# A change to a kernel

A Trainium2 kernel in raw Bass. Each change is traced through the code before it is run; then its result is given, and at the end why.

## The inputs

From the reference program:

~~~python
D_MODEL = 1024
BATCH = 1
SEQ = 512
DEPTH = 1
N_META = 16
D_CONV_GRP = D_MODEL
CONV_WIDTH = 3
CONV_HEADS = 8
SSD_HEADS = 16
SSD_HEAD_DIM = 64
D_SSD = SSD_HEADS * SSD_HEAD_DIM
SSD_GROUPS = 4
D_STATE = 128
SSD_CONV = 4
CHUNK = 128
D_MIX = D_CONV_GRP + D_SSD
SSD_XBC = D_SSD + 2 * SSD_GROUPS * D_STATE
D_IN_PROJ = 3 * D_CONV_GRP + D_SSD + SSD_XBC + SSD_HEADS
N_EXPERTS = 32
TOP_K = 4
D_FF = D_MODEL
SWIGLU_ALPHA = 1.702
SWIGLU_LIMIT = 7.0
MOE_BLOCK = 128
EPS = 1e-5
kernel_name = "hymba_conv_ssd_moe_layer"
_drawn_inputs = setup_inputs
def setup_inputs(seed: int = 0) -> dict:
    key = jax.random.key(seed)
    ks = jax.random.split(key, 24)
    f32 = jnp.float32
    nrm = lambda k, shp, s: jax.random.normal(k, shp, f32) * s
    dt = jnp.exp(jax.random.uniform(ks[9], (DEPTH, SSD_HEADS), f32)
                 * (jnp.log(0.1) - jnp.log(0.001)) + jnp.log(0.001))
    return {
        "x": nrm(ks[0], (BATCH, SEQ, D_MODEL), 1.0),
        "meta_tokens": nrm(ks[1], (N_META, D_MODEL), 1.0),
        "norm_mix_w": 1.0 + nrm(ks[2], (DEPTH, D_MODEL), 0.02),
        "w_in": nrm(ks[3], (DEPTH, D_MODEL, D_IN_PROJ), D_MODEL ** -0.5),
        "conv_short_w": nrm(ks[4], (DEPTH, CONV_WIDTH, D_CONV_GRP), CONV_WIDTH ** -0.5),
        "conv_norm_w": 1.0 + nrm(ks[5], (DEPTH, D_CONV_GRP), 0.02),
        "ssd_conv_w": nrm(ks[6], (DEPTH, SSD_CONV, SSD_XBC), SSD_CONV ** -0.5),
        "ssd_conv_b": nrm(ks[7], (DEPTH, SSD_XBC), 0.01),
        "ssd_dt_bias": dt + jnp.log(-jnp.expm1(-dt)),
        "ssd_a_log": jnp.log(jax.random.uniform(ks[8], (DEPTH, SSD_HEADS), f32, 1.0, 16.0)),
        "ssd_d": 1.0 + nrm(ks[10], (DEPTH, SSD_HEADS), 0.1),
        "ssd_norm_w": 1.0 + nrm(ks[11], (DEPTH, D_SSD), 0.02),
        "w_out": nrm(ks[12], (DEPTH, D_MIX, D_MODEL), D_MIX ** -0.5),
        "norm_ffn_w": 1.0 + nrm(ks[13], (DEPTH, D_MODEL), 0.02),
        "router_w": nrm(ks[14], (DEPTH, D_MODEL, N_EXPERTS), D_MODEL ** -0.5),
        "router_b": nrm(ks[15], (DEPTH, N_EXPERTS), 0.01),
        "w_gate_up": nrm(ks[16], (DEPTH, N_EXPERTS, D_MODEL, 2 * D_FF), D_MODEL ** -0.5),
        "b_gate_up": nrm(ks[17], (DEPTH, N_EXPERTS, 2 * D_FF), 0.01),
        "w_down": nrm(ks[18], (DEPTH, N_EXPERTS, D_FF, D_MODEL), D_FF ** -0.5),
        "b_down": nrm(ks[19], (DEPTH, N_EXPERTS, D_MODEL), 0.01),
        "norm_final_w": 1.0 + nrm(ks[20], (D_MODEL,), 0.02),
    }
def setup_inputs(seed=0):
    import zlib
    import numpy as np
    out = dict(_drawn_inputs(seed))
    spreads = {}
    factors = {'b_gate_up': 8.0, 'b_down': 8.0, 'norm_final_w': 2.946}
    for name, (base, spread) in spreads.items():
        noise = np.random.default_rng([zlib.crc32(name.encode()), seed]).standard_normal(out[name].shape)
        drawn = base * np.exp(spread * noise) if base else spread * noise
        out[name] = __import__('jax').numpy.asarray(drawn.astype(out[name].dtype))
    for name, factor in factors.items():
        out[name] = (out[name] * factor).astype(out[name].dtype)
    return out
~~~

## The kernel

This version passes the check below. Parts that the changes do not touch are left out, as marked.

~~~python
from contextlib import ExitStack
import numpy as np
import concourse.bass as bass
from concourse import mybir
F32 = mybir.dt.float32
F32R = mybir.dt.float32r
BF16 = mybir.dt.bfloat16
I32 = mybir.dt.int32
U32 = mybir.dt.uint32
ALU = mybir.AluOpType
ACT = mybir.ActivationFunctionType
AX_X = mybir.AxisListType.X
ds = bass.ds
P = 128
D = 1024
KC = D // P
META = 16
SEQ = 512
LEN = META + SEQ
TT = SEQ // P
# ... lines 21 to 24 left out
EXPERTS, TOPK = 32, 4
EPS = 1e-5
ALPHA, LIMIT = 1.702, 7.0
BLOCK = 96
# ... lines 29 to 35 stand in the diff
LANES, LANE = 4, 32
GRANULES = BLOCK // LANE
QUARTER = D // LANES
FF_HALF = 512
FF_LANE = FF_HALF // LANES
# ... lines 41 to 51 left out
class Steps:
    def __init__(self, eng, sem):
        self.eng, self.sem, self.before, self.n = eng, sem, 0, 0
    def done(self, ins):
        ins.then_inc(self.sem, 1)
        self.n += 1
    def settled(self):
        self.eng.wait_ge(self.sem, self.before + self.n)
    def enter(self, i, per):
        self.start, self.per = self.before + self.n, per
        self.before, self.n = i * per + self.start, 0
    def leave(self, times):
        assert self.n == self.per, (self.n, self.per)
        self.before, self.n = self.start + self.per * times, 0
def build(nc, xT_d, xrow_d, par_d, wdt_d, win_d, wout_d, rows_d, rw_d, rb_d, moe_d, bgu_d, bd_d, out_d):
    ctx = ExitStack()
    with ctx:
        def sem(name):
            return ctx.enter_context(nc.semaphore(name))
        def sb(name, shape, dt=F32):
            return ctx.enter_context(nc.sbuf_tensor(name, shape, dt))
        acs_d = nc.dram_tensor("acs_scratch", [TT, HEADS, P], F32).ap()
# ... lines 74 to 80 stand in the diff
        with nc.sbuf_tensor("reg_vcs", [P, (2 + 2 * KC) * SEQ], F32) as reg_vcs:
            pass
        moe_f = sb("moe_f", [P, (2 + 2 * KC) * SEQ])
# ... lines 84 to 89 left out
        reg_x = sb("reg_x", [P, 2 * D])
        reg_b = sb("reg_b", [P, 2 * D])
        reg_tq = sb("reg_tq", [P, 2 * 532 + 2 * LEN])
        reg_t, reg_q = reg_tq[:, 0:2 * 532], reg_tq[:, 2 * 532:]
        def slot(s):
            return ring[:, s * PIECE:(s + 1) * PIECE] if s < SLOTS else ring2[:, (s - SLOTS) * PIECE:(s - SLOTS + 1) * PIECE]
        def view(region, at, *shape):
            n = int(np.prod(shape))
            v = region[:, at:at + n]
            if len(shape) == 2:
                v = v.rearrange("p (a b) -> p a b", a=shape[0])
            if len(shape) == 3:
                v = v.rearrange("p (a b c) -> p a b c", a=shape[0], b=shape[1])
            return v
# ... lines 104 to 109 left out
        xdt = view(reg_x, 0, HEADS, HD)
        xw = view(reg_x, D, HEADS, HD)
        b_tok = view(reg_b, 0, GROUPS, P)
        cb_m = view(reg_b, 512, GROUPS, P)
        state = view(reg_b, D, HEADS, HD)
# ... lines 115 to 122 left out
        score = view(ring, 4 * PIECE, HEADS, P)
        acs_b = view(ring, 5 * PIECE, HEADS, P)
        pk, t1, t2, t3 = (view(reg_cs, LEN * (KC + n), LEN) for n in range(4))
        pad_tile = view(reg_cs, LEN * (KC + 4), EXPERTS * CAPACITY * 2 // P).bitcast(I32)
        h2 = view(late_a, 0, TT, D)
        w_ffn, w_fin = view(reg_k, 0, D), view(reg_k, D, D)
        x_res = view(reg_x, 0, 2, D)
        n2b = view(reg_b, 0, 2, D)
        n2T = view(reg_v, 0, KC, P)
        junk = view(late_a, 5824, D)
        onehot = view(late_a, 4096, TT * TOPK, EXPERTS)
        posb = view(late_a, 4608, TT, EXPERTS)
        picked = view(late_a, 4736, TOPK, EXPERTS)
        logit = view(late_a, 4864, EXPERTS)
        flag = view(late_a, 4928, EXPERTS, BLOCKS_MAX - 1)
        cum = view(late_a, 5120, EXPERTS * (BLOCKS_MAX - 1))
        hit = view(late_a, 5312, EXPERTS * (BLOCKS_MAX - 1))
        hit2 = view(late_a, 5504, EXPERTS * (BLOCKS_MAX - 1))
        gm = view(late_a, 5696, TT, EXPERTS)
        b_down = view(reg_x, 0, D)
        gT = view(late_a, 6848, TT, P)
        xg = view(moe_f, 5120, GRANULES, QUARTER)
        y_sb = view(moe_f, 1024, GRANULES, QUARTER)
        xT = view(moe_f, 1792, KC, BLOCK)
# ... lines 147 to 153 stand in the diff
        dtk = sb("dtk", [P, (TT + 1) * 80])
        dec = sb("dec", [P, HEADS])
# ... lines 156 to 170 left out
        top_i = sb("top_i", [P, 8], U32)
        top_f = sb("top_f", [P, 8])
        gates = sb("gates", [P, TT * TOPK])
        small = sb("small", [P, 8])
        cnt = sb("cnt", [P, EXPERTS])
        pos_f = sb("pos_f", [P, TT * TOPK])
        pos_i = sb("pos_i", [P, TT * TOPK], U32)
        val = sb("val", [P, TT * TOPK * 2], I32)
        more_f = sb("more_f", [P, 4])
        more_i = sb("more_i", [P, 4], I32)
        blocks = sb("blocks", [P, 2 * LIST + 6], I32)
# ... lines 182 to 188 stand in the diff
        w_in = [sem(f"w_in{s}") for s in range(PIECES)]
        consts = sem("consts")
# ... lines 191 to 208 left out
        x_res_in, out_done, h2_ready, h2_ss, n2_ready, n2_out = (
            [sem("x_res_in0"), sem("x_res_in1")], sem("out_done"), sem("h2_ready"), sem("h2_ss"), sem("n2_ready"),
# ... lines 211 to 216 left out
        idx_in, idx_moved, x_in, xT_ready, lane_ready = (
            sem("idx_in"), sem("idx_moved"), sem("x_in"), sem("xT_ready"), sem("lane_ready"))
        bias_in, up_raw, bias_ready = sem("bias_in"), sem("up_raw"), sem("bias_ready")
# ... lines 220 to 231 stand in the diff
        A_TILES, A_ITER = 4, XBC_TILES // 4
        B_TILES, B_USES = 6, 8
# ... lines 234 to 237 left out
        FREE_C = 1 + XBC_TILES // 2 + 4 * TT
        FREE0 = 1 + XBC_TILES // 2
# ... lines 240 to 245 stand in the diff
        def pair(k, hf, n):
            return bank[:, 2 * (k % 2) + hf, 0:n]
# ... lines 248 to 251 left out
        def _(sp):
# ... lines 253 to 261 left out
            def hold(sem, value):
                sp.wait_ge(sem, value)
                sp.sem_inc(sp_passed, 1)
            with sp.Fori(1, A_ITER) as i:
                for s in range(2):
                    hold(wl_ready, i * A_TILES - 1 + s)
                    sp.dma_start(slot(s)[:, 0:KC * 256], win_d[ds(2 * i + s, 1)]).then_inc(w_in[s], 16)
            def second(i, waits):
                for s in range(3):
                    if waits:
                        hold(wl_ready, WT_B + (i * B_TILES - B_TILES) + 4 + s)
# ... lines 273 to 293 left out
            def wout(r, s):
                sp.dma_start(slot(s)[:, 0:2 * D], wout_d[r]).then_inc(w_in[s], 16)
# ... lines 296 to 306 left out
                wout(r, WOUT_SLOT[r])
            sp.wait_ge(tile_done, TD_C + KC)
# ... lines 309 to 314 stand in the diff
                    sp.dma_start(x_res[:, m % 2, :], xrow_d[(m + 2) * P:(m + 3) * P, :]).then_inc(x_res_in[m % 2], 16)
                if m == 2:
                    for n in range(8):
                        sp.wait_ge(wout_used, 4 + n + 1)
                        if n < 2:
                            wout(n, n)
                        else:
                            q = n % SLOTS
                            sp.dma_start(slot(q), moe_d[0, q]).then_inc(w_in[q], 16)
            sp.dma_start(bias, bgu_d).then_inc(bias_in, 16)
            sp.wait_ge(list_ready, 1)
            sp.dma_start(list_d, more_i[0:EXPERTS, 0:2]).then_inc(list_out, 16)
            sp.wait_ge(list_out, 16)
            sp.dma_start(blocks[0:1, 2 * EXPERTS:2 * LIST],
                         list_d.rearrange("(o q) t -> o (q t)", o=1)).then_inc(list_in, 16)
            def pieces(j, e):
                for q in range(PIECES):
                    hold(piece_used, j * PIECES + (q + 1 - PIECES))
# ... lines 333 to 336 left out
            n_blocks = sp.value_load(blocks[0:1, 2 * LIST + 4:2 * LIST + 5], min_val=EXPERTS, max_val=LIST - 1)
            with sp.If(n_blocks > EXPERTS):
                with sp.Fori(EXPERTS, n_blocks) as j:
                    e = sp.value_load(blocks[0:1, ds(2 * j + 1, 1)], min_val=0, max_val=EXPERTS - 1)
                    pieces(j, e)
            hold(piece_used, n_blocks * PIECES)
# ... lines 343 to 357 stand in the diff
            sp.wait_ge(out_out, 16 * TT)
        @block.gpsimd
        def _(pool):
            steps = Steps(pool, pool_steps)
            g = nc.gpsimd
            steps.done(g.memset(ones[:, :], 1.0))
            steps.done(g.memset(ident[:, :], 0.0))
# ... lines 365 to 371 stand in the diff
                            pattern=[[-1, P]], channel_multiplier=1).then_inc(consts, 1)
            g.affine_select(out=mask[:, :], in_=mask[:, :], compare_op=ALU.is_ge, fill=0.0, base=0,
                            pattern=[[1, P]], channel_multiplier=-1).then_inc(consts, 1)
            g.affine_select(out=lt_bf[:, :], in_=ones_bf[:, :], compare_op=ALU.is_gt, fill=0.0, base=0,
                            pattern=[[1, P]], channel_multiplier=-1).then_inc(consts, 1)
            for t, pattern, base in ((iota_e, [[1, EXPERTS]], 0), (iota_cap, [[CAPACITY, EXPERTS]], 0),
                                     (blk_base, [[CAPACITY, EXPERTS], [BLOCK, BLOCKS_MAX - 1]], BLOCK),
                                     (blk_expert, [[1, EXPERTS], [0, BLOCKS_MAX - 1]], 0)):
                g.iota(t[:, :], pattern=pattern, base=base, channel_multiplier=0,
                       allow_small_or_imprecise_dtypes=True).then_inc(consts, 1)
            g.iota(qcol[:, :], pattern=[[1, 1]], base=1, channel_multiplier=1,
# ... lines 383 to 389 stand in the diff
            pool.dma_start(table_d.rearrange("(p r) t -> p (r t)", p=P), pad_tile).then_inc(table_filled, 16)
            def hold(*waits):
                for sem, value in waits:
                    pool.wait_ge(sem, value)
                pool.sem_inc(pool_passed, 1)
            pool.wait_ge(xbc_ready, XBC_TILES)
            g.tensor_copy(chunk, xbc[:, :, META:META + P]).then_inc(chunk_ready, 1)
            with pool.Fori(1, TT) as i:
# ... lines 398 to 409 stand in the diff
                                         in_=val[:, 2 * c:2 * c + 2], in_offset=None).then_inc(table_out, 16)
            steps.settled()
            pool.wait_ge(table_out, 16 * TT * TOPK)
# ... lines 413 to 425 stand in the diff
                                         in_offset=bass.IndirectOffsetOnAxis(
                                             ap=idx_next[:, 2 * n:2 * n + 1].bitcast(U32), axis=0),
# ... lines 428 to 462 stand in the diff
            a = nc.scalar
            for c in range(KC):
# ... lines 465 to 471 left out
            for c in range(KC):
                act.wait_ge(norm_ready, c + 1)
                a.copy(n_hi[:, c, :], nT[:, c, :]).then_inc(nh_ready, 1)
            def split(n, done, s, t, here=None):
# ... lines 476 to 479 left out
                a.copy(w_hi[:, n % 2, :], slot(s)[:, t * KC * P:(t + 1) * KC * P]).then_inc(wh_ready, 1)
# ... lines 481 to 486 left out
            steps.settled()
# ... lines 488 to 510 left out
            a.copy(b_tok[0:META, :, :].rearrange("p g n -> p (g n)"), bank[0:META, 6, :]).then_inc(meta_b, 1)
            with act.Fori(0, TT) as i:
# ... lines 513 to 527 left out
                a.copy(b_tok.rearrange("p g n -> p (g n)"), bank[:, 6, :]).then_inc(b_ready, 1)
# ... lines 529 to 571 left out
            def root(m):
                act.wait_ge(h2_ready, m + 1)
                a.activation(junk, h2[:, m, :], ACT.Square, accum_out=small[:, m:m + 1]).then_inc(h2_ss, 1)
                act.wait_ge(rs_raw, GROUPS + 1 + m)
                a.activation(small[:, m:m + 1], small[:, m:m + 1], ACT.Sqrt).then_inc(rs_root, 1)
            def route(m):
                act.wait_ge(n2T_done, m + 1)
                act.wait_ge(logit_done, m)
                a.copy(n2T.rearrange("p c t -> p (c t)"),
                       bank[:, 2 * m:2 * m + 2, :].rearrange("p a b -> p (a b)")).then_inc(n2T_ready, 1)
                act.wait_ge(top_ready, m + 1)
                a.activation(gates[:, m * TOPK:(m + 1) * TOPK], top[:, 0:TOPK], ACT.Exp, bias=small[:, 4:5],
# ... lines 584 to 591 left out
            route(3)
            act.wait_ge(gmT_done, 1)
# ... lines 594 to 609 stand in the diff
                a.activation(junk, o_sb[m], ACT.Square, accum_out=small[:, m:m + 1]).then_inc(h2_ss, 1)
                act.wait_ge(o_ms, m + 1)
                a.activation(small[:, m:m + 1], small[:, m:m + 1], ACT.Sqrt).then_inc(rs_root, 1)
        @block.vector
        def _(dve):
# ... lines 615 to 617 left out
            def rooted(base=None):
                roots[0] += 1
                dve.wait_ge(rs_root, roots[0] if base is None else base)
# ... lines 621 to 623 left out
            for hf in range(2):
                v.tensor_scalar(t1[:, hf * HALF:(hf + 1) * HALF], pair(hf, 0, HALF), 1.0 / D, EPS, ALU.mult, ALU.add
                                ).then_inc(free[hf], 1)
            rooted()
            steps.done(v.reciprocal(t1, t1))
            steps.settled()
            dve.wait_ge(par_in, 32)
            for c in range(KC):
                v.scalar_tensor_tensor(nT[:, c, :], nT[:, c, :], col("norm_mix", c), t1, ALU.mult, ALU.mult
# ... lines 633 to 652 left out
            dve.wait_ge(consts, 1)
# ... lines 654 to 657 left out
            dve.wait_ge(consts, 2)
            for c in range(TT + 1):
                lo, hi = (0, META) if c == 0 else (META + (c - 1) * P, META + c * P)
                v.tensor_tensor_scan(t2[0:HEADS, lo:hi], ones[0:HEADS, 0:hi - lo], t1[0:HEADS, lo:hi], 0.0,
                                     ALU.mult, ALU.add).then_inc(acs_ready, 1)
            dve.wait_ge(wend_e, 5)
            v.tensor_tensor(pk[32:32 + HEADS, :], t3[0:HEADS, :], pk[0:HEADS, :], ALU.mult).then_inc(pk_ready, 1)
            v.tensor_copy(pk[64:64 + HEADS, :], t2[0:HEADS, :]).then_inc(pk_ready, 1)
            with dve.Fori(0, A_ITER) as i:
                steps.enter(i, 3 * A_TILES)
                for t in range(A_TILES):
# ... lines 669 to 671 left out
                    steps.done(v.tensor_scalar(conv_acc[:, 0:LEN], stage[:, 0:LEN], tap(0),
                                               par[:, ds(i * A_TILES + t + PAR["ssd_bias"], 1)], ALU.mult, ALU.add))
                    for k in range(1, 4):
                        steps.settled()
                        ins = v.scalar_tensor_tensor(conv_acc[:, 0:LEN], stage[:, k:k + LEN], tap(k),
                                                     conv_acc[:, 0:LEN], ALU.mult, ALU.add)
# ... lines 678 to 687 left out
            v.tensor_tensor(xw[0:META, :, :], bank[0:META, 4:6, :].rearrange("p a (h d) -> p (a h) d", d=HD),
                            dtk[0:META, 32:48].unsqueeze(2).to_broadcast([META, HEADS, HD]), ALU.mult).then_inc(meta_x, 1)
            dve.wait_ge(meta_done, 1)
# ... lines 691 to 697 stand in the diff
                steps.enter(i, 12)
                def freed(n):
# ... lines 700 to 706 left out
                def head_norms(i, gated=None):
# ... lines 708 to 712 left out
                    steps.settled()
                    for t in range(2):
                        yc = y_turns[:, ds(i * 2 + t, 1), :].rearrange("p o l -> p (o l)")
                        v.scalar_tensor_tensor(yc, yc, par[:, ds(i * 2 + (t + PAR["conv_norm"] - 2), 1)],
                                               sqb[:, t, 0:SEQ], ALU.mult, ALU.mult).then_inc(yc_ready, 1)
# ... lines 718 to 723 left out
                steps.done(v.tensor_tensor(cb_m, bank[:, 7, :].rearrange("p (g l) -> p g l", g=GROUPS),
                                           mask[:, :].unsqueeze(1).to_broadcast([P, GROUPS, P]), ALU.mult))
# ... lines 726 to 758 left out
                def gate_conv(k, t):
                    dve.wait_ge(tile_done, used(k))
                    steps.settled()
                    v.tensor_tensor(y_conv[:, ds(i * 2 + t, 1), :].rearrange("p o l -> p (o l)"), v_sb[:, t, :],
                                    pair(k, 0, SEQ), ALU.mult).then_inc(free[k % 2], 1)
# ... lines 764 to 776 left out
                v.tensor_tensor(state.rearrange("p h d -> p (h d)"), state.rearrange("p h d -> p (h d)"),
                                bank[:, 6:8, :].rearrange("p a b -> p (a b)"), ALU.add).then_inc(state_ready, 1)
# ... lines 779 to 789 left out
            def group_norm(g):
# ... lines 791 to 797 left out
                for t in range(2):
                    v.scalar_tensor_tensor(y_ssd[:, 2 * g + t, :], y_ssd[:, 2 * g + t, :], col("ssd_norm", 2 * g + t),
                                           sq[:, 0, 0:SEQ], ALU.mult, ALU.mult).then_inc(ys_ready, 1)
            dve.wait_ge(y_free, TT)
            for k in range(KC):
# ... lines 803 to 807 left out
                v.tensor_tensor(y_ssd[:, k, :], y_ssd[:, k, :], z_sb[:, k % 2, :], ALU.mult).then_inc(yz_ready, 1)
# ... lines 809 to 813 left out
            def residual(m):
                dve.wait_ge(out_done, m + 1)
                dve.wait_ge(x_res_in[m % 2], 16 * (m // 2 + 1))
                v.tensor_tensor(h2[:, m, :], x_res[:, m % 2, :], bank[:, 2 * m:2 * m + 2, :].rearrange("p a b -> p (a b)"),
                                ALU.add).then_inc(h2_ready, 1)
                dve.wait_ge(h2_ss, m + 1)
                v.tensor_scalar(small[:, m:m + 1], small[:, m:m + 1], 1.0 / D, EPS, ALU.mult, ALU.add).then_inc(rs_raw, 1)
                rooted()
                steps.done(v.reciprocal(small[:, m:m + 1], small[:, m:m + 1]))
                steps.settled()
# ... lines 824 to 827 left out
                v.scalar_tensor_tensor(n2b[:, m % 2, :], h2[:, m, :], small[:, m:m + 1], w_ffn, ALU.mult, ALU.mult
                                       ).then_inc(n2_ready, 1)
            def choose(m):
                dve.wait_ge(logit_done, m + 1)
                dve.wait_ge(router_in, 32)
                steps.done(v.tensor_tensor(logit, bank[:, 2 * m, 0:EXPERTS], rb[:, :], ALU.add))
                steps.settled()
                steps.done(v.max(top[:, :], logit))
                steps.settled()
                v.tensor_scalar(small[:, 4:5], top[:, 0:1], -1.0, None, ALU.mult).then_inc(top_ready, 1)
                steps.done(v.max_index(top_i[:, :], top[:, :], logit))
                steps.settled()
                steps.done(v.tensor_copy(top_f[:, :], top_i[:, :]))
                steps.settled()
                for k in range(TOPK):
                    ins = v.tensor_scalar(onehot[:, m * TOPK + k, :], iota_e[:, :], top_f[:, k:k + 1], None, ALU.is_equal)
                steps.done(ins)
                steps.settled()
                steps.done(v.tensor_reduce(logit, onehot[:, m * TOPK:(m + 1) * TOPK, :].rearrange("p k e -> p e k"),
                                           AX_X, ALU.add))
                steps.settled()
                v.tensor_copy(m_bf[:, m * EXPERTS:(m + 1) * EXPERTS], logit).then_inc(m_ready, 1)
                dve.wait_ge(gate_e, m + 1)
                steps.done(v.reciprocal(small[:, 6:7], small[:, 5:6]))
# ... lines 852 to 857 stand in the diff
                steps.settled()
                steps.done(v.tensor_tensor(picked, onehot[:, m * TOPK:(m + 1) * TOPK, :],
                                           posb[:, m, :].unsqueeze(1).to_broadcast([P, TOPK, EXPERTS]), ALU.mult))
                steps.settled()
                pm = pos_f[:, m * TOPK:(m + 1) * TOPK]
                steps.done(v.tensor_reduce(pm, picked, AX_X, ALU.add))
                steps.settled()
                v.tensor_copy(pos_i[:, m * TOPK:(m + 1) * TOPK], pm).then_inc(pos_ready, 1)
# ... lines 866 to 878 left out
            steps.settled()
# ... lines 880 to 882 left out
            steps.settled()
            flags = flag.rearrange("p e b -> p (e b)")
            steps.done(v.memset(hit, 1.0))
            steps.settled()
# ... lines 887 to 908 left out
            dve.sem_inc(gm_ready, 1)
            def x_transposed(n):
                dve.wait_ge(x_in, n * (16 * GRANULES))
                v.transpose(xT.rearrange("p b (g r) -> p g b r", g=GRANULES),
                            xg.rearrange("p g (b r) -> p g b r", r=LANE)).then_inc(xT_ready, 1)
            dve.sem_inc(gu_free, 2)
            dve.wait_ge(bias_in, 16)
            up_bias = bias.rearrange("p (n k b) -> p n k b", k=2, b=FF_BLOCKS)[:, :, 1, :]
            v.tensor_scalar(up_bias, up_bias, 1.0, None, ALU.add).then_inc(bias_ready, 1)
# ... lines 918 to 920 left out
            n_blocks = dve.value_load(blocks[0:1, 2 * LIST + 4:2 * LIST + 5], min_val=EXPERTS, max_val=LIST - 1)
            with dve.Fori(0, n_blocks) as j:
                e = dve.value_load(blocks[0:1, ds(2 * j + 1, 1)], min_val=0, max_val=EXPERTS - 1)
                def swiglu(h):
                    gu = bank[:, 2 * h:2 * h + 2, :].rearrange("p a b -> p (a b)")[:, 0:GRANULES * 2 * FF_LANE]
# ... lines 926 to 928 left out
                    dve.wait_ge(piece_used, j * PIECES + (4 * h + 4))
                    v.transpose(glu.rearrange("p b (g r) -> p g b r", g=GRANULES), gate).then_inc(gate_raw, 1)
                    dve.wait_ge(gate_raw, j * 2 + h + 1)
                    for b in range(FF_BLOCKS):
                        ins = v.tensor_scalar(glu[:, b, :], glu[:, b, :], bias_col(0, b), LIMIT, ALU.add, ALU.min)
                    ins.then_inc(glu_ready, 1)
                    v.transpose(up.rearrange("p b (g r) -> p g b r", g=GRANULES), lin).then_inc(gu_free, 1)
                    dve.wait_ge(gu_free, j * 2 + h + 3)
                    for b in range(FF_BLOCKS):
                        ins = v.tensor_scalar(up[:, b, :], up[:, b, :], bias_col(1, b), 1.0 - LIMIT, ALU.add, ALU.max)
# ... lines 939 to 941 left out
                    v.scalar_tensor_tensor(up, up, 1.0 + LIMIT, glu, ALU.min, ALU.mult).then_inc(lin_ready, 1)
                    dve.wait_ge(lin_ready, j * 2 + h + 1)
                    dve.wait_ge(sig_ready, j * 2 + h + 1)
                    v.tensor_tensor(act_h[h], up, sig, ALU.mult).then_inc(act_ready, 1)
# ... lines 946 to 971 stand in the diff
                v.tensor_scalar(small[:, m:m + 1], small[:, m:m + 1], 1.0 / D, EPS, ALU.mult, ALU.add).then_inc(o_ms, 1)
                if m + 1 < TT:
# ... lines 974 to 976 left out
                steps.settled()
                v.scalar_tensor_tensor(o_sb[m], o_sb[m], small[:, m:m + 1], w_fin, ALU.mult, ALU.mult
                                       ).then_inc(o_ready, 1)
        @block.tensor
        def _(pe):
            mm = nc.tensor.matmul
            def wtile(s, c, t):
                return slot(s)[:, (t * KC + c) * P:(t * KC + c + 1) * P]
            def mm3(out, n, c, first, width):
                for m, (w, x) in enumerate(((w_hi, n_hi), (w_hi, n_lo), (w_lo, n_hi))):
                    ins = mm(out, w[:, n % 2, c * P:(c + 1) * P], x[:, c, first:first + width],
                             start=c == 0 and m == 0, stop=c == KC - 1 and m == 2)
                return ins
            pe.wait_ge(consts, 2)
            for c in range(KC):
                pe.wait_ge(sq_ready, c + 1)
                for hf in range(2):
                    ins = mm(pair(hf, 0, HALF), ones[:, :], sqb[:, c % 2, hf * HALF:(hf + 1) * HALF],
# ... lines 995 to 997 left out
            for c in range(KC):
                pe.wait_ge(norm_ready, c + 1)
                for hf in range(2):
# ... lines 1001 to 1031 left out
            with pe.Fori(0, TT) as i:
# ... lines 1033 to 1070 left out
                for t in range(2):
                    pe.wait_ge(sq_ready, i * 2 + (KC + 1 + t))
                    pe.wait_ge(free[t], i * 4 + FREE0 + 3)
                    mm(pair(t, 0, SEQ), ones[:, :], sqb[:, t, 0:SEQ], start=True, stop=True).then_inc(tile_done, 1)
# ... lines 1075 to 1121 left out
            def logits(m):
                pe.wait_ge(n2T_ready, m + 1)
                pe.wait_ge(router_in, 32)
                for c in range(KC):
                    ins = mm(bank[:, 2 * m, 0:EXPERTS], n2T[:, c, :], rw[:, c * EXPERTS:(c + 1) * EXPERTS],
                             start=c == 0, stop=c == KC - 1)
                ins.then_inc(logit_done, 1)
            def rank(m):
                pe.wait_ge(m_ready, m + 1)
                for n in range(m + 1):
                    ins = mm(bank[:, 2 * m + 1, 0:EXPERTS], (lt_bf if n == m else ones_bf)[:, :],
                             m_bf[:, n * EXPERTS:(n + 1) * EXPERTS], start=n == 0, stop=n == m)
                if m == TT - 1:
                    for n in range(TT):
# ... lines 1136 to 1142 stand in the diff
                for r in range(4, 8):
                    ins = out_proj(r, m, WOUT_SLOT[r], False, r == 7)
# ... lines 1145 to 1168 left out
            pe.sem_inc(out_done, 1)
# ... lines 1170 to 1172 left out
            pe.wait_ge(gm_ready, 1)
            for m in range(TT):
                ins = nc.tensor.transpose(bank[0:EXPERTS, 5, m * P:(m + 1) * P], gm[:, m, :], ident[:, :])
            ins.then_inc(gmT_done, 1)
            pe.wait_ge(list_in, 16)
            n_blocks = pe.value_load(blocks[0:1, 2 * LIST + 4:2 * LIST + 5], min_val=EXPERTS, max_val=LIST - 1)
            with pe.Fori(0, n_blocks) as j:
                def lanes(b, x, at, w, first, last):
                    out = bank[:, b:b + 2, :].rearrange("p a b -> p (a b)")
                    for g in range(GRANULES):
                        for l in range(LANES):
                            ins = mm(out[l * LANE:(l + 1) * LANE, g * QUARTER:(g + 1) * QUARTER],
                                     x[:, at, g * LANE:(g + 1) * LANE], w[:, l * QUARTER:(l + 1) * QUARTER],
                                     start=first and g != 1, stop=last, skip_group_check=True)
                    return ins
                def piece(q):
                    pe.wait_ge(w_in[q], j * 16 + 16 * (HELD[q] + 1))
                    for u in range(2):
                        w = slot(q)[:, u * D:(u + 1) * D]
# ... lines 1192 to 1197 left out
                    ins.then_inc(piece_used, 1)
                pe.wait_ge(xT_ready, j + 1)
                pe.wait_ge(gu_free, j * 2 + 1)
                for q in range(4):
                    piece(q)
# ... lines 1203 to 1209 stand in the diff
                pe.wait_ge(act_ready, j * 2 + 2)
                piece(10)
                piece(11)
# ... lines 1213 to 1222 stand in the diff
    import concourse.bacc as bacc
    from concourse.bass_utils import run_bass_kernel_spmd
# ... lines 1225 to 1231 left out
    x = a["x"].reshape(SEQ, D)
    tokens = np.concatenate([a["meta_tokens"], x], axis=0)
# ... lines 1234 to 1244 left out
    c_b, c_c, c_x, z, xbc = 0, D, 2 * D, 3 * D, 4 * D
# ... lines 1246 to 1249 left out
    win = np.stack([tiled(np.concatenate([w_in[:, m:m + P], w_in[:, n:n + P]], axis=1)) for m, n in pairs])
    wdt = chunks(w_in[:, 6 * D:6 * D + HEADS]).reshape(P, -1)
    wout = a["w_out"][0].reshape(8, 2, P, D).transpose(0, 2, 1, 3).reshape(8, P, 2 * D)
    rows = np.broadcast_to(np.concatenate([a["norm_ffn_w"][0], a["norm_final_w"]]), (P, 2 * D))
# ... lines 1254 to 1272 left out
~~~

## The check

Each version is built for the chip and then run in the instruction-level simulator with its race detector on. The run must end, and the outputs must be finite and agree with the reference within bounds. A version can fail by a data race, a semaphore race, a deadlock, NaN or inf, wrong values, a read of memory that it has not written, or a refusal by the build. The simulator fills memory that was never written with NaN and refuses most reads of bytes that still belong to an earlier tile. The race detector takes semaphore waits and drains, with what follows from them, as order. Queue order serves between TensorE's matmuls and transposes, except in the row-tile case below; on another engine it does not order a compute instruction's write after an earlier compute instruction's read, whatever the distance. It also counts as data races, when nothing orders them, two engines on one PSUM bank and 32-partition quadrant, reads included; two matmuls from different row tiles of one tiling mode into one bank and quadrant; and two Pool instructions in which different Q7 cores both read or both write the same 16 partitions, the cores being counted from each operand's start partition. A wait on an engine's compute instruction covers its earlier compute instructions. Most reads of SBUF or PSUM bytes last written under another tensor's name are refused, padding included.

## Change 1, to the kernel above

~~~diff
--- before.py
+++ after.py
@@ -29,7 +29,7 @@
 BLOCKS_MAX = -(-SEQ // BLOCK)
 CAPACITY = BLOCKS_MAX * BLOCK
 LIST = 2 * EXPERTS
-PAD = 4096
+SPARE = EXPERTS * CAPACITY // P
 GU, DN = 8, 4
 PIECE = KC * 256
 PIECES = GU + DN
@@ -74,7 +74,7 @@
         n2_d = nc.dram_tensor("n2_scratch", [SEQ, D], F32).ap()
         table_d = nc.dram_tensor("slot_table", [EXPERTS * CAPACITY, 2], I32).ap()
         list_d = nc.dram_tensor("block_list", [EXPERTS, 2], I32).ap()
-        yk_d = nc.dram_tensor("expert_rows", [TOPK * SEQ, D], F32).ap()
+        acc_d = nc.dram_tensor("expert_sum", [SEQ + SPARE, D], F32).ap()
         ring = sb("ring", [P, SLOTS * PIECE])
         late_a = sb("reg_a", [P, XBC_TILES * LEN])
         reg_a = late_a
@@ -147,7 +147,7 @@
         glu, up, sig = (view(moe_f, 2560 + n * FF_BLOCKS * BLOCK, FF_BLOCKS, BLOCK) for n in range(3))
         bias = view(moe_f, 6144, EXPERTS * 4 * FF_BLOCKS)
         act_h = [view(moe_f, 3712 + n * FF_BLOCKS * BLOCK, FF_BLOCKS, BLOCK) for n in range(2)]
-        yk = view(ring, 0, 3 * TOPK, D)
+        acc = view(ring, 0, TT, D)
         o_sb = [view(r, n * D, D) for r in (reg_b, reg_x) for n in range(2)]
         par = sb("par", [P, PAR_W])
         wdt = sb("wdt", [P, KC * HEADS])
@@ -182,7 +182,7 @@
         idx_raw = sb("idx_raw", [P, GRANULES * 2], I32)
         idx_next = sb("idx_next", [P, GRANULES * 2], I32)
         idx_now = sb("idx_now", [P, GRANULES * 2], I32)
-        lane_off = sb("lane_off", [P, GRANULES * 2], I32)
+        lane_off = sb("lane_off", [P, GRANULES], I32)
         bank = ctx.enter_context(nc.psum_tensor("bank", [P, 8, 512], F32))
         xT_in = [sem(f"xT_in{n}") for n in range(4)]
         par_in, rows_in, router_in = sem("par_in"), sem("rows_in"), sem("router_in")
@@ -220,12 +220,12 @@
         piece_used, gu_free, glu_ready, sig_ready, act_ready = (
             sem("piece_used"), sem("gu_free"), sem("glu_ready"), sem("sig_ready"), sem("act_ready"))
         gate_raw, up_ready, lin_ready = sem("gate_raw"), sem("up_ready"), sem("lin_ready")
-        y_ready, y_free_moe, y_out, y_room = sem("y_ready"), sem("y_free_moe"), sem("y_out"), sem("y_room")
-        bd_in, gm_ready, gmT_done, gmT_ready, bias_done, bias_added = (
-            sem("bd_in"), sem("gm_ready"), sem("gmT_done"), sem("gmT_ready"), sem("bias_done"), sem("bias_added"))
-        yk_in, o_sum, o_ms, o_ready, out_out = (
-            [sem(f"yk_in{n}") for n in range(3)], sem("o_sum"), sem("o_ms"), sem("o_ready"), sem("out_out"))
-        yk_half = [sem("yk_half_first"), sem("yk_half_last")]
+        y_ready, y_out, y_room = sem("y_ready"), sem("y_out"), sem("y_room")
+        bd_in, gm_ready, gmT_done, gmT_ready, bias_done = (
+            sem("bd_in"), sem("gm_ready"), sem("gmT_done"), sem("gmT_ready"), sem("bias_done"))
+        acc_in, o_sum, o_ms, o_ready, out_out = (
+            [sem(f"acc_in{n}") for n in range(TT)], sem("o_sum"), sem("o_ms"), sem("o_ready"), sem("out_out"))
+        h2_out, gate_kept = sem("h2_out"), sem("gate_kept")
         sp_passed, pool_passed = sem("sp_passed"), sem("pool_passed")
         dve_steps, act_steps, pool_steps = sem("dve_steps"), sem("act_steps"), sem("pool_steps")
         free = [free_a, free_b]
@@ -240,6 +240,7 @@
         WOUT_SLOT = [4, 5, 0, 1, 2, 3, 4, 5]
         WOUT_USE = [1, 1, 10, 10, 6, 2, 2, 2]
         LAST_TILE = [2, 3, 4, 5, 6, 7, 0, 1]
+        BIAS_BANK = [0, 2, 6, 4]
         HELD = [11, 11, 6, 2, 2, 2] + [0] * (PIECES - SLOTS)
         Z_AT = [(0, 0), (1, 0), (0, 1), (1, 1), (2, 0), (2, 1), (3, 0), (3, 1)]
         Z_USE = [9, 9, 5, 1]
@@ -309,6 +310,8 @@
             for q in range(SLOTS, PIECES):
                 sp.dma_start(slot(q), moe_d[0, q]).then_inc(w_in[q], 16)
             for m in range(TT):
+                sp.wait_ge(h2_ready, m + 1)
+                sp.dma_start(acc_d[m * P:(m + 1) * P, :], h2[:, m, :]).then_inc(h2_out, 16)
                 sp.wait_ge(n2_ready, m + 1)
                 sp.dma_start(n2_d[m * P:(m + 1) * P, :], n2b[:, m % 2, :]).then_inc(n2_out[m % 2], 16)
                 if m + 2 < TT:
@@ -343,15 +346,7 @@
             sp.dma_start(b_down[0:EXPERTS, :], bd_d).then_inc(bd_in, 16)
             hold(y_out, n_blocks * (16 * GRANULES))
             for m in range(TT):
-                if m >= 3:
-                    sp.wait_ge(o_sum, m - 2)
-                rows = yk_d.rearrange("(k t) d -> t k d", k=TOPK)[m * P:(m + 1) * P]
-                if 0 < m < TT - 1:
-                    sp.dma_start(yk[:, m % 3 * TOPK:(m % 3 + 1) * TOPK, :], rows).then_inc(yk_in[m % 3], 16)
-                else:
-                    for hf in range(2):
-                        sp.dma_start(yk[:, 2 * hf:2 * hf + 2, :], rows[:, 2 * hf:2 * hf + 2, :]
-                                     ).then_inc(yk_in[0] if hf == 0 else yk_half[m // (TT - 1)], 16)
+                sp.dma_start(acc[:, m, :], acc_d[m * P:(m + 1) * P, :]).then_inc(acc_in[m], 16)
             for m in range(TT):
                 sp.wait_ge(o_ready, m + 1)
                 sp.dma_start(out_d[m * P:(m + 1) * P, :], o_sb[m]).then_inc(out_out, 16)
@@ -365,7 +360,10 @@
             steps.done(g.memset(mask[:, :], 1.0))
             steps.done(g.memset(ones_bf[:, :], 1.0))
             steps.done(g.memset(pk[:, :], 0.0))
-            steps.done(g.memset(pad_tile, PAD * LANES))
+            steps.done(g.memset(pad_tile, 0))
+            steps.settled()
+            pads = pad_tile.rearrange("p (n t) -> p n t", t=2)
+            steps.done(g.iota(pads[:, :, 0], pattern=[[LANES, SPARE]], base=SEQ * LANES, channel_multiplier=0))
             steps.done(g.memset(blocks[:, :], 0))
             steps.settled()
             g.affine_select(out=ident[:, :], in_=ident[:, :], compare_op=ALU.not_equal, fill=1.0, base=0,
@@ -383,7 +381,6 @@
                    allow_small_or_imprecise_dtypes=True).then_inc(consts, 1)
             v3 = val[:, :].rearrange("p (m k t) -> p m k t", m=TT, k=TOPK)
             g.iota(v3[:, :, :, 0], pattern=[[P * LANES, TT], [0, TOPK]], base=0, channel_multiplier=LANES).then_inc(consts, 1)
-            g.iota(v3[:, :, :, 1], pattern=[[P * LANES, TT], [SEQ * LANES, TOPK]], base=0, channel_multiplier=LANES).then_inc(consts, 1)
             b2 = blocks[:, 0:2 * EXPERTS].rearrange("p (e t) -> p e t", t=2)
             g.iota(b2[:, :, 0], pattern=[[CAPACITY, EXPERTS]], base=0, channel_multiplier=0).then_inc(consts, 1)
             g.iota(b2[:, :, 1], pattern=[[1, EXPERTS]], base=0, channel_multiplier=0).then_inc(consts, 1)
@@ -398,12 +395,13 @@
                 hold((state_ready, i + 1))
                 g.tensor_copy(chunk, xbc[:, :, ds(i * P + META, P)]).then_inc(chunk_ready, 1)
             pool.wait_ge(table_filled, 16)
-            pool.wait_ge(consts, 12)
+            pool.wait_ge(consts, 11)
             for m in range(TT):
                 if m == TT - 1:
                     pool.wait_ge(out_done, TT)
                     steps.done(g.memset(xg, 0.0))
                 pool.wait_ge(pos_ready, m + 1)
+                pool.wait_ge(gate_kept, m + 1)
                 for k in range(TOPK):
                     c = m * TOPK + k
                     g.indirect_dma_start(out=table_d, out_offset=bass.IndirectOffsetOnAxis(ap=pos_i[:, c:c + 1], axis=0),
@@ -413,13 +411,18 @@
             for s in n2_out:
                 pool.wait_ge(s, 16 * TT // 2)
             n2_parts = n2_d.rearrange("t (l x) -> (t l) x", l=LANES)
-            yk_parts = yk_d.rearrange("t (l x) -> (t l) x", l=LANES)
+            acc_parts = acc_d.rearrange("t (l x) -> (t l) x", l=LANES)
+            raw, nxt, now = (x[:, :].rearrange("p (g t) -> p g t", t=2) for x in (idx_raw, idx_next, idx_now))
             def list_rows(base):
                 for l in range(LANES):
                     pool.dma_start(idx_raw[l * LANE:(l + 1) * LANE, :],
                                    table_d[ds(base, BLOCK), :].rearrange("(r g) t -> r (g t)", g=GRANULES)).then_inc(idx_in, 16)
             def lane_rows():
-                return g.tensor_tensor(idx_next[:, :], idx_raw[:, :], lane_off[:, :], ALU.add)
+                g.tensor_tensor(nxt[:, :, 0], raw[:, :, 0], lane_off[:, :], ALU.add).then_inc(idx_moved, 1)
+                g.tensor_copy(nxt[:, :, 1].bitcast(F32), raw[:, :, 1].bitcast(F32)).then_inc(idx_moved, 1)
+            def keep_rows():
+                g.tensor_copy(now[:, :, 0], nxt[:, :, 0]).then_inc(idx_moved, 1)
+                g.tensor_copy(now[:, :, 1].bitcast(F32), nxt[:, :, 1].bitcast(F32)).then_inc(idx_moved, 1)
             def gather():
                 for n in range(GRANULES):
                     g.indirect_dma_start(out=xg[:, n, :], out_offset=None, in_=n2_parts,
@@ -428,35 +431,37 @@
                                          bounds_check=SEQ * LANES - 1, oob_is_err=False).then_inc(x_in, 16)
             def scatter():
                 for n in range(GRANULES):
-                    g.indirect_dma_start(out=yk_parts, in_=y_sb[:, n, :], in_offset=None,
+                    g.indirect_dma_start(out=acc_parts, in_=y_sb[:, n, :], in_offset=None,
                                          out_offset=bass.IndirectOffsetOnAxis(
-                                             ap=idx_now[:, 2 * n + 1:2 * n + 2].bitcast(U32), axis=0),
-                                         bounds_check=TOPK * SEQ * LANES - 1, oob_is_err=False).then_inc(y_out, 16)
+                                             ap=idx_now[:, 2 * n:2 * n + 1].bitcast(U32), axis=0),
+                                         bounds_check=(SEQ + SPARE) * LANES - 1, oob_is_err=True, compute_op=ALU.add
+                                         ).then_inc(y_out, 16)
             list_rows(0)
             pool.wait_ge(lane_ready, LANES)
             pool.wait_ge(idx_in, 16 * LANES)
-            lane_rows().then_inc(idx_moved, 1)
-            pool.wait_ge(idx_moved, 1)
+            lane_rows()
+            pool.wait_ge(idx_moved, 2)
             gather()
             pool.wait_ge(list_in, 16)
             n_blocks = pool.value_load(blocks[0:1, 2 * LIST + 4:2 * LIST + 5], min_val=EXPERTS, max_val=LIST - 1)
             pool.wait_ge(x_in, 16 * GRANULES)
-            g.tensor_copy(idx_now[:, :], idx_next[:, :]).then_inc(idx_moved, 1)
-            pool.wait_ge(idx_moved, 2)
+            keep_rows()
+            pool.wait_ge(idx_moved, 4)
+            pool.wait_ge(h2_out, 16 * TT)
             pool.sem_inc(y_room, 1)
             with pool.Fori(0, n_blocks) as j:
                 base = pool.value_load(blocks[0:1, ds(2 * j + 2, 1)], min_val=0, max_val=EXPERTS * CAPACITY - BLOCK)
                 list_rows(base)
                 hold((idx_in, j * (16 * LANES) + 32 * LANES))
-                lane_rows().then_inc(idx_moved, 1)
-                hold((idx_moved, j * 2 + 3), (xT_ready, j + 1))
+                lane_rows()
+                hold((idx_moved, j * 4 + 6), (xT_ready, j + 1))
                 gather()
-                hold((y_ready, j + 1))
+                hold((y_ready, j + 2))
                 scatter()
                 hold((y_out, j * (16 * GRANULES) + 16 * GRANULES), (x_in, j * (16 * GRANULES) + 32 * GRANULES))
+                keep_rows()
+                hold((idx_moved, j * 4 + 8))
                 pool.sem_inc(y_room, 1)
-                g.tensor_copy(idx_now[:, :], idx_next[:, :]).then_inc(idx_moved, 1)
-                hold((idx_moved, j * 2 + 4))
         @block.scalar
         def _(act):
             steps = Steps(act, act_steps)
@@ -594,16 +599,18 @@
             a.copy(gT[0:EXPERTS].rearrange("p m t -> p (m t)"), bank[0:EXPERTS, 5, :]).then_inc(gmT_ready, 1)
             act.wait_ge(list_in, 16)
             n_blocks = act.value_load(blocks[0:1, 2 * LIST + 4:2 * LIST + 5], min_val=EXPERTS, max_val=LIST - 1)
-            act.sem_inc(y_free_moe, 1)
+            act.sem_inc(y_ready, 1)
             with act.Fori(0, n_blocks) as j:
                 for h in range(2):
                     act.wait_ge(glu_ready, j * 2 + h + 1)
                     a.activation(sig, glu, ACT.Sigmoid, scale=ALPHA).then_inc(sig_ready, 1)
                 act.wait_ge(piece_used, j * PIECES + PIECES)
                 act.wait_ge(y_room, j + 1)
-                a.copy(y_sb.rearrange("p g x -> p (g x)"), bank[:, 4:6, :].rearrange("p a b -> p (a b)")[:, 0:GRANULES * QUARTER]
-                       ).then_inc(y_ready, 1)
-                act.sem_inc(y_free_moe, 1)
+                y = bank[:, 4:6, :].rearrange("p a b -> p (a b)")
+                for n in range(GRANULES):
+                    ins = a.activation(y_sb[:, n, :], y[:, n * QUARTER:(n + 1) * QUARTER], ACT.Copy,
+                                       scale=idx_now[:, 2 * n + 1:2 * n + 2].bitcast(F32))
+                ins.then_inc(y_ready, 1)
             a.activation(small[:, 7:8], ones[:, 0:1], ACT.Sqrt).then_inc(rs_root, 1)
             for m in range(TT):
                 act.wait_ge(o_sum, m + 1)
@@ -691,7 +698,7 @@
             v.tensor_copy(state.rearrange("p h d -> p (h d)"),
                           bank[:, 4:6, :].rearrange("p a b -> p (a b)")).then_inc(state_ready, 1)
             dve.wait_ge(table_filled, 16)
-            dve.wait_ge(consts, 12)
+            dve.wait_ge(consts, 11)
             for l in range(LANES):
                 v.memset(lane_off[l * LANE:(l + 1) * LANE, :], l).then_inc(lane_ready, 1)
             with dve.Fori(0, TT) as i:
@@ -852,6 +859,9 @@
                 steps.settled()
                 gm = gates[:, m * TOPK:(m + 1) * TOPK]
                 steps.done(v.tensor_scalar(gm, gm, small[:, 6:7], None, ALU.mult))
+                steps.settled()
+                v3 = val[:, :].rearrange("p (m k t) -> p m k t", m=TT, k=TOPK)
+                v.tensor_copy(v3[:, m, :, 1].bitcast(F32), gm).then_inc(gate_kept, 1)
             def place(m):
                 dve.wait_ge(rank_done, m + 1)
                 steps.done(v.tensor_tensor(posb[:, m, :], bank[:, 2 * m + 1, 0:EXPERTS], iota_cap[:, :], ALU.add))
@@ -946,26 +956,13 @@
                 swiglu(0)
                 swiglu(1)
                 x_transposed(j + 2)
-            for m in range(TT):
-                dve.wait_ge(bias_done, m + 1)
-                b = 2 * (m % 2)
-                v.tensor_tensor(h2[:, m, :], h2[:, m, :], bank[:, b:b + 2, :].rearrange("p a b -> p (a b)"), ALU.add
-                                ).then_inc(bias_added, 1)
-            dve.wait_ge(bias_added, TT)
             roots[0] += 1
             def combine(m):
-                dve.wait_ge(yk_in[m % 3], 16 * (m // 3 + 1))
-                acc = h2[:, m, :]
-                for k in range(TOPK):
-                    if m in (0, TT - 1) and k == 2:
-                        dve.wait_ge(yk_half[m // (TT - 1)], 16)
-                    ins = v.scalar_tensor_tensor(o_sb[m], yk[:, m % 3 * TOPK + k, :],
-                                                 gates[:, m * TOPK + k:m * TOPK + k + 1], acc, ALU.mult, ALU.add)
-                    acc = o_sb[m]
-                    if k < TOPK - 1:
-                        steps.done(ins)
-                        steps.settled()
-                ins.then_inc(o_sum, 1)
+                dve.wait_ge(bias_done, m + 1)
+                dve.wait_ge(acc_in[m], 16)
+                b = BIAS_BANK[m]
+                v.tensor_tensor(o_sb[m], acc[:, m, :], bank[:, b:b + 2, :].rearrange("p a b -> p (a b)"), ALU.add
+                                ).then_inc(o_sum, 1)
             combine(0)
             for m in range(TT):
                 dve.wait_ge(h2_ss, TT + m + 1)
@@ -1136,7 +1133,7 @@
                         ins = mm(bank[:, 2 * m + 1, EXPERTS:2 * EXPERTS], ones_bf[:, :],
                                  m_bf[:, n * EXPERTS:(n + 1) * EXPERTS], start=n == 0, stop=n == m)
                 ins.then_inc(rank_done, 1)
-            pe.wait_ge(consts, 12)
+            pe.wait_ge(consts, 11)
             for m in range(3):
                 if m == 2:
                     n2_transposes(0)
@@ -1203,7 +1200,7 @@
                 pe.wait_ge(gu_free, j * 2 + 2)
                 for q in range(4, GU):
                     piece(q)
-                pe.wait_ge(y_free_moe, j + 1)
+                pe.wait_ge(y_ready, j + 1)
                 pe.wait_ge(act_ready, j * 2 + 1)
                 piece(8)
                 piece(9)
@@ -1213,10 +1210,10 @@
             pe.wait_ge(gmT_ready, 1)
             pe.wait_ge(bd_in, 16)
             for m in range(TT):
-                if m >= 2:
-                    pe.wait_ge(bias_added, m - 1)
+                if m == TT - 1:
+                    pe.wait_ge(y_ready, n_blocks + 1)
                 for hf in range(2):
-                    ins = mm(bank[:, 2 * (m % 2) + hf, :], gT[0:EXPERTS, m, :], b_down[0:EXPERTS, hf * 512:(hf + 1) * 512],
+                    ins = mm(bank[:, BIAS_BANK[m] + hf, :], gT[0:EXPERTS, m, :], b_down[0:EXPERTS, hf * 512:(hf + 1) * 512],
                              start=True, stop=True)
                 ins.then_inc(bias_done, 1)
 def kernel(**inputs):
~~~

### Trace

1. The hunks in order.
 - `SPARE = EXPERTS * CAPACITY // P` replaces `PAD`.
 - DRAM `acc_d` [SEQ + SPARE, D] replaces `yk_d`.
 - `acc` is ring words 0..4095.
 - `lane_off` shrinks to [P, GRANULES].
 - `y_free_moe`, `bias_added`, `yk_in` and `yk_half` go. `acc_in`, `h2_out` and `gate_kept` come.
 - `BIAS_BANK` is [0, 2, 6, 4].
 - SP stores `h2` to `acc_d`, and at the end loads `acc`.
 - Pool fills pads by iota, drops one `consts` iota, splits index and gate moves, and scatters with `compute_op=ALU.add`.
 - ACT scales y by the gate.
 - DVE stores gates into `val` and combines with one add per tile.
 - PE waits on `y_ready` and writes the bias to four bank pairs.

2. Pad table. BLOCKS_MAX is 6, CAPACITY 576, the table has 18432 rows, and SPARE is 144. `pad_tile` holds 288 words per partition, so `pads[:, :, 0]` has 144 entries, as the pattern `[[LANES, SPARE]]` has. Values are 2048 + 4r, with r the table row mod 144. The top row is 512 + 143 = 655, inside 656. Do two pads of one block share a destination, which the Trainium skill forbids for an accumulate (only one addend of a repeated index lands)? A block is 96 consecutive rows, distinct mod 144, and one expert holds a token once. `steps.settled()` stands between memset and iota, and again before the table DMA. Destinations are unique.

3. Constants. The increments are ident 1, mask 2, lt_bf 3, four iotas 7, qcol 8, v3 token 9, and two for b2, giving 11. All three late waits now say 11. No wait is left for a twelfth increment.

4. Gates. After `steps.done(v.tensor_scalar(gm...` comes `steps.settled()`, then the copy into `v3[:, m, :, 1]` with `gate_kept`. Pool waits `gate_kept, m + 1` before the indirect DMA that reads `val`. The token column is written by the iota under `consts`. Pool waits for 11. Both halves of each pair are written before the read.

5. Index moves. Before the loop `lane_rows` gives 2 and `keep_rows` gives 4. Trip 0 waits for 6, then 8. Trip 1 waits for 10, then 12. The formulas j*4+6 and j*4+8 hold to the last trip. May `list_rows(base)` overwrite `idx_raw` under `lane_rows`? The preceding `idx_moved` hold covers it. `idx_next` is rewritten only after the gather's `x_in` hold and the `keep_rows` hold. The int32 add has matching [P, 3] views, and the gate copy uses F32 views. Nothing overlaps.

6. `y_ready`. ACT gives 1 before the loop and 1 per trip. PE's wait j+1 means trip j-1's evacuation of banks 4 and 5 is done. Pool's wait j+2 means trip j's y is written. Could the initial `act.sem_inc` let PE into bank 5 while ACT still copies `gT` from it? PE also waits `act_ready, j * 2 + 1`, which follows `sig_ready`, an ACT instruction after that copy. `idx_now` is rewritten after `y_ready` j+2 and `y_out`. The next ACT trip waits for `y_room`, raised after the 8-count hold. That handshake is ordered, with no cycle among Pool, ACT and PE.

7. Accumulates. A trip's three DMAs touch different rows, and `hold((y_out, j * (16 * GRANULES) + 16 * GRANULES)...` ends each trip. `pool.wait_ge(h2_out, 16 * TT)` puts the four `h2` stores first, a full count of 64. Issuing from Pool is the form the Trainium skill requires for a DMA that accumulates. Real rows are seeded and serialised.

8. Who writes `acc_d` rows 512..655 first? SP stores rows m*P to (m+1)*P for m = 0..3, which ends at 511. No printed line fills the spare rows. With 2048 assignments and at least 32 blocks of 96 slots (3072), pads are certain. Their first accumulate adds 0 times y onto unwritten DRAM. The gather still skips pads, and `xg` was zeroed, so that y is finite. SP's loads read only rows 0..511, so the spare values reach no output. Whether the check counts an accumulate's destination as a read is not settled by the printed lines. This is a real suspicion left standing.

9. Final load. `hold(y_out, n_blocks * (16 * GRANULES))` and `hold(piece_used, n_blocks * PIECES)` precede the loads into ring slots 0 and 1. Each tile has its own `acc_in[m]`. The load is ordered after the scatters and after the weights' last use.

10. Bias banks. Pairs 0/1 and 2/3 were last read by DVE before the second `act_ready`, on which PE waited. Pair 4/5 waits `y_ready, n_blocks + 1`. Pair 6/7 was last read in routing, before the `list_in` PE waited for. The combine add has one PSUM input. The banks are free.

11. Removed waits. The old DVE code ended the bias loop with `dve.wait_ge(bias_added, TT)` before any `combine`. What else did that wait protect? `b_down = view(reg_x, 0, D)`. `o_sb` is built for r in (reg_b, reg_x), n in 0..1, so it is reg_b+0, reg_b+D, reg_x+0, reg_x+D. So `o_sb[2]` is exactly the words of `b_down`. PE reads `b_down[0:EXPERTS, ...]` for every m, m = 3 included.

12. By hand: `combine(2)` waits `bias_done, 3` and `acc_in[2]`, then writes `o_sb[2]`, partitions 0..31 included. PE's m = 3 matmuls wait `y_ready, n_blocks + 1` and read the same 32 partitions. Does `acc_in[2]` order them? Its chain is SP, then `y_out`, Pool, and `y_ready` from ACT. PE's m = 3 hangs off that same `y_ready` as a separate branch. `bias_done` 3 comes from m = 2 and covers nothing later. DVE's earlier waits in the tail, `h2_ss` and the roots, come from ACT, which waits on `o_sum`. No printed wait asks for the fourth `bias_done` before this write. The three lines left out in that loop are not guessed at. So a DVE write of `reg_x` and a PE read of it stand unordered.

13. Likewise `combine(3)` writes reg_x+D, which is not `b_down`, and tiles 0 and 1 go to reg_b. Only tile 2 collides. Timing may well favour PE, since the DMA of `acc` takes microseconds, but the detector takes semaphore order and not elapsed time.

14. Weighing. The `b_down`/`o_sb[2]` overlap is unordered on every schedule and is a fault by the stated rules. The unwritten spare rows come earlier in the run, but their values are never consumed, and whether they are refused is open. The likeliest result is a data race on `reg_x`, with a read of never-written DRAM as the alternative.

Verdict before the run: it fails with a data race (chance of passing: 7 in 100).

### Result

The version failed with a data race.

~~~text
RaceCondition: Single-core race (core 0)
WRITE(reg_x) without proper synchronization with prior op READ(reg_x) which is PE instruction #11630, but this WRITE is only synchronized with PE instructions through #11629.
Prior Instruction I-3838 :  PE Matmult wait:S[y_ready]>=R[PE_tmp_3835] out=[dt.float32@bank_set+2048:[[4096, 128], [1, 512]]] in=[dt.float32@reg_x_set:[[2048, 32], [1, 512]], dt.float32@reg_a_set+7232:[[8448, 32], [1, 128]]] start_tensor_calc=True stop_tensor_calc=True tile_size=(32, 128) tile_position=(0, 0) 
Current Instruction I-2343 : DVE TensorTensor wait:S[acc_in2]>=16 out=[dt.float32@reg_x_set:[[2048, 128], [1, 1024]]] in=[dt.float32@ring_set+2048:[[12288, 128], [1, 1024]], dt.float32@bank_set+3072:[[4096, 128], [1, 1024]]] op=AluOpType.add  update:S[o_sum]++1
~~~

## Trying a fix

Step 12. The WRITE of reg_x at I-2343 is the add of `combine(2)` into `o_sb[2]`, synchronized only through PE #11629; the READ, I-3838 (#11630), is a `b_down` matmul of m = 3. A repair must make tile 2 wait for the fourth `bias_done`.

~~~diff
--- before.py
+++ after.py
@@ -959,5 +959,5 @@
             roots[0] += 1
             def combine(m):
-                dve.wait_ge(bias_done, m + 1)
+                dve.wait_ge(bias_done, min(m + 2, TT))
                 dve.wait_ge(acc_in[m], 16)
                 b = BIAS_BANK[m]
~~~

Tile 2 now waits for `bias_done` 4, counted after both m = 3 matmuls, so the last reads of `b_down` precede the write. PE needs only ACT's final `y_ready` for that count and nothing from the combine, so no cycle appears. Tiles 0 and 1 use reg_b. The scatters onto the unwritten spare rows ran before this message without a refusal. Wrong sums or a late race remain possible but unlikely. Chance of passing: 88 in 100.

The patched version passed the check.

The pass confirms that waiting for the fourth `bias_done` orders tile 2's write; no chip ran it. It cures the fault. Tiles 0 and 1 write `reg_b`, so their larger counts are unneeded order. "A repair must" is too strong: separate words for `b_down` would also serve. "PE needs only ACT's final `y_ready`" is false: `gmT_ready` and `bd_in` are waited for too, and neither comes from the combine, so the conclusion about cycles stands.

## Why change 1 failed

The deciding rule, from the check, is that a wait orders only what leads to its increments. In the earlier kernel the bias loop's four `bias_done` waits, the fourth included, stood before any `combine`, with `dve.wait_ge(bias_added, TT)` behind them; the change put one `bias_done` wait into each `combine`, so that tile 2 waited only for the third.

The Trainium skill's architecture overview calls unsynchronised engine access to one memory a real hazard. A late PE would take output rows for biases on a chip.

The trace in hindsight. Steps 11 and 12 decided it, and the overlap and the missing order that they find hold. Step 11 credits the protection to the `bias_added` wait, but the fourth `bias_done` wait in the loop before it already gave that order. Step 12 leaned on three left-out lines in the DVE tail and said so; the message confirms that they hold no wait that orders this pair.

Step 8's doubt, accumulates onto the unwritten spare rows, is settled for the simulator by the patched version: it keeps those rows and the scatter, and it passed. In the printed lines only the accumulates themselves touch those rows, since SP's loads of `acc` end at row 511.

To carry over. When a change removes a wait for all iterations of a producer loop and leaves per-iteration waits, list which buffers the later iterations still read and check whether any output buffer written early shares their words under another view.
